# A change to a kernel

A Trainium2 kernel in Tile for eight cores. Each change is traced through the code before it is run; then its result is given, and at the end why.

## The inputs

From the reference program:

~~~python
D_MODEL = 2048
BATCH = 1
SEQ = 256
DEPTH = 2
SSD_HEADS = 32
SSD_HEAD_DIM = 64
SSD_WIDTH = SSD_HEADS * SSD_HEAD_DIM
SSD_STATE = 128
SSD_GROUPS = 4
SSD_CONV = 4
SSD_CHUNK = 128
SSD_CONV_DIM = SSD_WIDTH + 2 * SSD_GROUPS * SSD_STATE
DT_MIN = 0.001
DT_MAX = 0.1
SB_HEADS = 16
SB_HEAD_DIM = 128
SB_WIDTH = SB_HEADS * SB_HEAD_DIM
SB_BLOCK = 128
IN_DIM = SSD_WIDTH + SSD_CONV_DIM + SSD_HEADS + 3 * SB_WIDTH
MIX_WIDTH = SSD_WIDTH + SB_WIDTH
POOL_WINDOWS = (2, 4, 8, 16)
POOL_GROUP = D_MODEL // len(POOL_WINDOWS)
D_FF = 4 * D_MODEL
EPS = 1e-6
kernel_name = 'hybrid_ssd_stickbreak_pool_trunk'
_drawn_inputs = setup_float32
def setup_float32(seed: int = 0) -> dict:
    key = jax.random.key(0)
    ks = jax.random.split(key, 20)
    ne = (DEPTH + 1) // 2
    no = DEPTH // 2
    f32 = jnp.float32
    def normal(k, shape, s):
        return jax.random.normal(k, shape, f32) * s
    def gain(k, shape):
        return 1.0 + 0.02 * jax.random.normal(k, shape, f32)
    dt0 = jnp.exp(jax.random.uniform(ks[5], (ne, SSD_HEADS), f32, math.log(DT_MIN), math.log(DT_MAX)))
    return {
        'x': normal(ks[0], (BATCH, SEQ, D_MODEL), 1.0),
        'hyb_norm': gain(ks[1], (ne, D_MODEL)),
        'hyb_w_in': normal(ks[2], (ne, D_MODEL, IN_DIM), D_MODEL ** -0.5),
        'ssd_conv_w': normal(ks[3], (ne, SSD_CONV, SSD_CONV_DIM), SSD_CONV ** -0.5),
        'ssd_conv_b': normal(ks[4], (ne, SSD_CONV_DIM), 0.02),
        'ssd_dt_bias': dt0 + jnp.log(-jnp.expm1(-dt0)),
        'ssd_a_log': jnp.log(jax.random.uniform(ks[6], (ne, SSD_HEADS), f32, 1.0, 16.0)),
        'ssd_d': 1.0 + 0.1 * jax.random.normal(ks[7], (ne, SSD_HEADS), f32),
        'ssd_out_norm': gain(ks[8], (ne, SSD_WIDTH)),
        'sb_q_norm': gain(ks[9], (ne, SB_HEAD_DIM)),
        'sb_k_norm': gain(ks[10], (ne, SB_HEAD_DIM)),
        'hyb_w_out': normal(ks[11], (ne, MIX_WIDTH, D_MODEL), MIX_WIDTH ** -0.5),
        'pool_norm': gain(ks[12], (no, D_MODEL)),
        'pool_w': normal(ks[13], (no, len(POOL_WINDOWS), POOL_GROUP, POOL_GROUP), POOL_GROUP ** -0.5),
        'pool_b': normal(ks[14], (no, D_MODEL), 0.02),
        'pool_scale': gain(ks[15], (no, D_MODEL)),
        'mlp_norm': gain(ks[16], (DEPTH, D_MODEL)),
        'mlp_w_up': normal(ks[17], (DEPTH, D_MODEL, D_FF), D_MODEL ** -0.5),
        'mlp_w_down': normal(ks[18], (DEPTH, D_FF, D_MODEL), D_FF ** -0.5),
    }
def setup_float32(seed=0):
    import zlib
    import numpy as np
    out = dict(_drawn_inputs(seed))
    spreads = {}
    factors = {'ssd_conv_b': 3.349,
     'ssd_out_norm': 4.717,
     'sb_q_norm': 8.0,
     'sb_k_norm': 21.883,
     'pool_norm': 19.87,
     'pool_b': 15.188,
     'pool_scale': 17.9,
     'mlp_norm': 2.772}
    for name, (base, spread) in spreads.items():
        noise = np.random.default_rng([zlib.crc32(name.encode()), seed]).standard_normal(out[name].shape)
        drawn = base * np.exp(spread * noise) if base else spread * noise
        out[name] = __import__('jax').numpy.asarray(drawn.astype(out[name].dtype))
    for name, factor in factors.items():
        out[name] = (out[name] * factor).astype(out[name].dtype)
    return out
def setup_inputs():
    return {k: jnp.asarray(v).astype(jnp.bfloat16) for k, v in setup_float32(0).items()}
~~~

## The kernel

This version passes the check below. Lines that stand in the diff are not repeated here, as marked.

~~~python
import ml_dtypes
import numpy as np
from concourse import bass, mybir
ALL = ("core_a", "core_b", "hbm")
GR = [list(range(8))]
BF = mybir.dt.bfloat16
F32 = mybir.dt.float32
# ... lines 8 to 13 stand in the diff
        "mlp_norm": (None, ALL),
        "pool_norm": (None, ALL),
        "pool_b": (None, ALL),
        "pool_scale": (None, ALL),
        "ssd_out_norm": (None, ALL),
        "ssd_dt_bias": (None, ALL),
        "ssd_a_log": (None, ALL),
        "ssd_d": (None, ALL),
        "pool_w": (None, ("core_a", "core_b"), None, "hbm"),
        "mlp_w_up": (None, None, ALL),
        "mlp_w_down": (None, ALL, None),
    }
def const_tables():
    i = np.arange(128)
    ident = np.eye(128)
    uinc = (i[:, None] <= i[None, :]) * 1.0
    ustr = (i[:, None] < i[None, :]) * 1.0
    lstr = (i[:, None] > i[None, :]) * 1.0
    ones = np.ones((128, 128))
    c = np.concatenate([ident, uinc, ones, uinc, ustr, lstr], axis=1)
    pool = np.zeros((4, 128, 3, 128))
    for g, win in enumerate((2, 4, 8, 16)):
        t, tp = i[:, None], i[None, :]
        band = (t <= tp) & (t > tp - win)
        pool[g, :, 0, :] = band / np.minimum(tp + 1, win) - ident
        pool[g, :, 1, :] = band / win - ident
        pool[g, :, 2, :] = ((t - 128) > tp - win) / win
    pair = np.zeros((4, 128, 8))
    for g in range(4):
        pair[g, :, 2 * g : 2 * g + 2] = 1.0
    b = ml_dtypes.bfloat16
    return c.astype(b), pool.reshape(4, 128, 384).astype(b), pair.astype(b)
def kernel(tc, ins, outs):
    nc = tc.nc
    V, S, G, T = nc.vector, nc.scalar, nc.gpsimd, nc.tensor
    cst_np, pool_np, pair_np = const_tables()
    cst_d = nc.inline_tensor(cst_np, name="cst_tab")
    pool_d = nc.inline_tensor(pool_np, name="pool_tab")
    pair_d = nc.inline_tensor(pair_np, name="pair_tab")
    import contextlib
    with contextlib.ExitStack() as es:
# ... lines 55 to 70 stand in the diff
            nc.sync.dma_start(out=xt[h][:], in_=x[0, h * 128 : (h + 1) * 128, :])
        ident, uinc, ones = cst[:, 0:128], cst[:, 128:256], cst[:, 256:384]
        mask3 = cst[:, 128:512]
# ... lines 74 to 79 stand in the diff
            return w_in[0, :, bass.ds(idx * n + base, n)].rearrange("(k p) c -> p k c", p=128)
        w_xbc = wp.tile([128, 16, 512], BF, name="w_xbc")
        w_vz = wp.tile([128, 16, 516], BF, name="w_vz")
        w_vdt, w_z = w_vz[:, :, 0:260], w_vz[:, :, 260:516]
        w_qk = wp.tile([128, 16, 512], BF, name="w_qk")
        for kq in range(2):
            ks = slice(kq * 8, kq * 8 + 8)
            nc.sync.dma_start(out=w_xbc[:, ks, 0:256], in_=wcols(sp, 2048, 256)[:, ks, :])
            nc.sync.dma_start(out=w_xbc[:, ks, 256:384], in_=wcols(sp, 4096, 128, 2)[:, ks, :])
            nc.sync.dma_start(out=w_xbc[:, ks, 384:512], in_=wcols(sp, 4608, 128, 2)[:, ks, :])
        nc.sync.dma_start(out=w_vdt[:, :, 256:260], in_=wcols(sp, 5120, 4))
        nc.sync.dma_start(out=w_vdt[:, :, 0:256], in_=wcols(sp, 9248, 256))
        nc.sync.dma_start(out=w_z, in_=wcols(sp, 0, 256))
        nc.sync.dma_start(out=w_qk[:, :, 0:256], in_=wcols(sp, 5152, 256))
# ... lines 94 to 100 stand in the diff
        rowld(8, 4, cw[0, :, bass.ds((ap_ // 2) * 128 + 2048, 128)])
        rowld(12, 4, cw[0, :, bass.ds((ap_ // 2) * 128 + 2560, 128)])
        rowld(16, 2, rows2(cb[0, bass.ds(ap_ * 256, 256)]))
        rowld(18, 1, rows2(cb[0, bass.ds((ap_ // 2) * 128 + 2048, 128)]))
        rowld(19, 1, rows2(cb[0, bass.ds((ap_ // 2) * 128 + 2560, 128)]))
        rowld(20, 2, rows2(ins["ssd_out_norm"][0, :]))
        rowld(22, 1, rows2(ins["sb_q_norm"][0, :]))
        rowld(23, 1, rows2(ins["sb_k_norm"][0, :]))
# ... lines 109 to 156 stand in the diff
        def rsqrt_(out, in_, scale, eps):
            V.tensor_scalar(out=out, in0=in_, scalar1=scale, scalar2=eps, op0=OP.mult, op1=OP.add)
# ... lines 159 to 172 stand in the diff
                    T.transpose(tr[:, j, :], xt[h][:, k * 128 : (k + 1) * 128], ident)
                V.tensor_tensor(
                    out=hT[:, q * 8 : q * 8 + 8, h * 128 : (h + 1) * 128],
                    in0=tr[:],
# ... lines 177 to 192 stand in the diff
                o = dst_ps[:, h * 128 : (h + 1) * 128]
                T.matmul(o, lhsT=ones, rhs=hi[:], start=True, stop=False)
# ... lines 195 to 225 stand in the diff
                for k in range(kq * 8, kq * 8 + 8):
                    T.matmul(
                        pb[b][:], lhsT=w_xbc[:, k, b * 128 : b * 128 + 128], rhs=hT[:, k, :],
                        start=(k == 0), stop=(k == 15),
                    )
# ... lines 231 to 237 stand in the diff
                op0=OP.mult, op1=OP.add,
            )
            for tap in range(3):
                V.scalar_tensor_tensor(
                    out=acc[:], in0=xp[:, b, 1 + tap : 257 + tap], scalar=vc[:, w0 + tap : w0 + tap + 1], in1=acc[:],
# ... lines 243 to 250 stand in the diff
                T.matmul(
                    pv[:], lhsT=hT[:, k, h * 128 : h * 128 + 128], rhs=w_vdt[:, k, :], start=(k == 0), stop=(k == 15)
                )
            V.scalar_tensor_tensor(
# ... lines 255 to 263 stand in the diff
        V.scalar_tensor_tensor(out=dt[:], in0=dtr[:], scalar=0.0, in1=dta[:], op0=OP.max, op1=OP.add)
# ... lines 265 to 278 stand in the diff
                if sb == lb:
                    T.matmul(sg[:, h, :], lhsT=Lh[:, sb, h, :], rhs=uinc, start=True, stop=True)
                else:
                    T.matmul(sg[:, h, :], lhsT=Lh[:, 0, h, :], rhs=ones, start=True, stop=False)
                    T.matmul(sg[:, h, :], lhsT=Dh[:, h, :], rhs=uinc, start=False, stop=True)
            S.activation(out=E[:, i, :], in_=sg[:].rearrange("p a b -> p (a b)"), func=ACT.Exp)
# ... lines 285 to 299 stand in the diff
                T.transpose(xtp[:, b, :], xc[:, b, c * 128 : c * 128 + 128], ident)
            V.tensor_tensor(
                out=xdt[:, c, :].rearrange("p (a b) -> p a b", a=4),
                in0=xtp[:].rearrange("p a (q b) -> p (a q) b", q=2),
# ... lines 304 to 315 stand in the diff
        for h in range(4):
            b, q = h // 2, (h % 2) * 64
            hs = slice(h * 64, h * 64 + 64)
# ... lines 319 to 328 stand in the diff
            V.tensor_tensor(out=gT[:, b, :], in0=t1[:], in1=zs[:, b, :], op=OP.mult)
            S.activation(out=gsq[:, b, :], in_=gT[:, b, :], func=ACT.Square)
        gss_ps = ps_ms.tile([128, 2], F32, name="ms")
        for c in range(2):
            for b in range(2):
                T.matmul(
# ... lines 335 to 341 stand in the diff
                (r,) = cc.sems
                inc = cc.remote_dma_broadcast_einops(dst, src, remote_sem=r, repeat=pat)
                cc.wait_inc(r, inc, acquire=[dst])
        def reduce_cols(dst, src):
            with tc.collective(replica_groups=GR, shared_outs=[dst], shared_ins=[src], sems=1) as cc:
# ... lines 347 to 378 stand in the diff
                )
            V.tensor_scalar(
# ... lines 381 to 387 stand in the diff
            )
            qtp = ps_ms.tile([128, 4, 128], BF, name="ms")
            for i in range(4):
                T.transpose(qtp[:, i, :], qh[:, i, :], ident)
            for i in range(2):
                V.tensor_scalar(
                    out=qkT[:, 2 * i : 2 * i + 2, h * 128 : h * 128 + 128], in0=qtp[:, 2 * i : 2 * i + 2, :],
                    scalar1=qn[:, i : i + 1], scalar2=None, op0=OP.mult,
                )
        for a in range(2):
# ... lines 398 to 414 stand in the diff
            T.matmul(bt[:, 128:256], lhsT=lstr, rhs=s[:, 128:256], start=True, stop=False)
# ... lines 416 to 446 stand in the diff
        def send_norm(tag, h, xb, gcol):
# ... lines 448 to 493 stand in the diff
                for n in range(4):
                    for k in range(2 * kk, 2 * kk + 2):
                        T.matmul(
# ... lines 497 to 534 stand in the diff
                T.matmul(yp2[:], lhsT=mtab[:, 256:384], rhs=zb[0][:], start=False, stop=True)
            x3[h] = ct(f"x3_{h}", [128, 256], F32)
# ... lines 537 to 553 stand in the diff
~~~

## The check

Each version is built for the chip and then run in the instruction-level simulator with its race detector on. The run must end, and the outputs must be finite and agree with the reference within bounds. A version can fail by a data race, a semaphore race, a deadlock, NaN or inf, wrong values, a read of memory that it has not written, or a refusal by the build. The simulator fills memory that was never written with NaN and refuses most reads of bytes that still belong to an earlier tile. Tile gives a tile its slot at its first write; tiles of one tag take their slots in the order in which the code first writes them, while other ready work may be reordered; a deadlock over slots is found when the kernel is built.

## Change 1, to the kernel above

~~~diff
--- before.py
+++ after.py
@@ -8,6 +8,7 @@
 ACT = mybir.ActivationFunctionType
 OP = mybir.AluOpType
 EPS = 1e-6
+SYNC = mybir.DependencyInfo(mybir.DependencyClass.Sync, mybir.DependencyReason.DATA)
 D = 2048
 def input_shard_spec():
     return {
@@ -55,16 +56,22 @@
         wp = es.enter_context(tc.tile_pool(name="wp", bufs=1))
         cp = es.enter_context(tc.tile_pool(name="cp", bufs=1))
         tp = es.enter_context(tc.tile_pool(name="tp", bufs=2))
+        mx_es = contextlib.ExitStack()
+        mp = mx_es.enter_context(tc.tile_pool(name="mp", bufs=1))
+        mt = mx_es.enter_context(tc.tile_pool(name="mt", bufs=2))
         ps_dn = es.enter_context(tc.psum_pool(name="ps_dn", bufs=4))
         ps_up = es.enter_context(tc.psum_pool(name="ps_up", bufs=2))
         ps_ms = es.enter_context(tc.psum_pool(name="ps_ms", bufs=2))
+        S.preload_act_table_set("natural_log_exp_and_others")
+        def mc(name, shape, dt):
+            return mp.tile(shape, dt, name=name)
         def ct(name, shape, dt):
             return cp.tile(shape, dt, name=name)
         x = ins["x"]
-        xt = [ct(f"xt{h}", [128, D], BF) for h in range(2)]
+        xt = [tp.tile([128, D], BF, name="allx_m") for h in range(2)]
         cst = ct("cst", [128, 768], BF)
-        rows_h = ct("rows_h", [16, 128], BF)
-        rows_s = ct("rows_s", [30, 128], BF)
+        rows_h = mc("rows_h", [16, 128], BF)
+        rows_s = mc("rows_s", [30, 128], BF)
         nc.scalar.dma_start(out=rows_h[:], in_=ins["hyb_norm"][0, :].rearrange("(a b) -> a b", b=128))
         nc.scalar.dma_start(out=cst[:], in_=cst_d[:, :])
         for h in range(2):
@@ -74,6 +81,7 @@
         ustr, lstr = cst[:, 512:640], cst[:, 640:768]
         sp = nc.sync.partition_id()
         ap_ = nc.scalar.partition_id()
+        gp = nc.gpsimd.partition_id()
         w_in = ins["hyb_w_in"]
         def wcols(eng_pid, base, n, div=1):
             idx = eng_pid if div == 1 else eng_pid // div
@@ -94,7 +102,7 @@
         nc.sync.dma_start(out=w_qk[:, :, 256:512], in_=wcols(sp, 7200, 256))
         cw, cb = ins["ssd_conv_w"], ins["ssd_conv_b"]
         def rowld(r, n, ap):
-            nc.scalar.dma_start(out=rows_s[r : r + n, :], in_=ap)
+            (nc.scalar if r < 20 else nc.gpsimd).dma_start(out=rows_s[r : r + n, :], in_=ap)
         rows2 = lambda ap: ap.rearrange("(a b) -> a b", b=128)
         rowld(0, 4, cw[0, :, bass.ds(ap_ * 256, 128)])
         rowld(4, 4, cw[0, :, bass.ds(ap_ * 256 + 128, 128)])
@@ -109,48 +117,52 @@
         rowld(24, 2, rows2(ins["mlp_norm"][0, :]))
         rowld(26, 2, rows2(ins["mlp_norm"][1, :]))
         rowld(28, 2, rows2(ins["pool_norm"][0, :]))
-        sml = ct("sml", [128, 12], BF)
-        nc.scalar.dma_start(out=sml[:, 0:4], in_=ins["ssd_dt_bias"][0, :].partition_broadcast(128))
-        nc.scalar.dma_start(out=sml[:, 4:8], in_=ins["ssd_a_log"][0, :].partition_broadcast(128))
-        nc.scalar.dma_start(out=sml[:, 8:12], in_=ins["ssd_d"][0, :].partition_broadcast(128))
-        pair = ct("pair", [128, 8], BF)
-        nc.scalar.dma_start(out=pair[:], in_=pair_d[bass.ds(ap_ // 2, 1), :, :].rearrange("a p s -> (a p) s"))
+        sml = mc("sml", [128, 12], BF)
+        nc.gpsimd.dma_start(out=sml[:, 0:4], in_=ins["ssd_dt_bias"][0, :].partition_broadcast(128))
+        nc.gpsimd.dma_start(out=sml[:, 4:8], in_=ins["ssd_a_log"][0, :].partition_broadcast(128))
+        nc.gpsimd.dma_start(out=sml[:, 8:12], in_=ins["ssd_d"][0, :].partition_broadcast(128))
+        pair = mc("pair", [128, 8], BF)
+        nc.gpsimd.dma_start(out=pair[:], in_=pair_d[bass.ds(gp // 2, 1), :, :].rearrange("a p s -> (a p) s"))
+        hist = []
+        wdeps = {"n": 4, "after": None}
+        def wload(out, in_):
+            d = nc.sync.dma_start(out=out, in_=in_)
+            if len(hist) >= wdeps["n"]:
+                tc.add_manual_dep(d.ins, hist[-wdeps["n"]].ins.name, SYNC, reason="few in flight")
+            if wdeps["after"] is not None:
+                tc.add_manual_dep(d.ins, wdeps["after"].ins.name, SYNC, reason="behind the exchange")
+                wdeps["after"] = None
+            hist.append(d)
         w_out = wp.tile([128, 4, D], BF, name="w_out")
         wo = ins["hyb_w_out"]
-        nc.sync.dma_start(
-            out=w_out[:, 0:2, :], in_=wo[0, bass.ds(sp * 256, 256), :].rearrange("(k p) c -> p k c", p=128)
-        )
-        nc.sync.dma_start(
-            out=w_out[:, 2:4, :], in_=wo[0, bass.ds(sp * 256 + 2048, 256), :].rearrange("(k p) c -> p k c", p=128)
-        )
+        for k in range(2):
+            src = wo[0, bass.ds(sp * 256 + 2048 * k, 256), :].rearrange("(k p) c -> p k c", p=128)
+            for j in range(2):
+                wload(w_out[:, 2 * k + j, :], src[:, j, :])
         xo = ct("xo", [128, 2, 256], BF)
-        nc.sync.dma_start(out=xo[:], in_=x[0, :, bass.ds(sp * 256, 256)].rearrange("(h p) c -> p h c", p=128))
-        w_up = [None, None]
-        w_dn = [None, None]
-        def load_up(layer, names):
+        wload(xo[:], x[0, :, bass.ds(sp * 256, 256)].rearrange("(h p) c -> p h c", p=128))
+        w_up, w_dn = [[None] * 2, [None] * 2], [[None] * 2, [None] * 2]
+        def load_up(layer, q, pool, name):
             src = ins["mlp_w_up"][layer].rearrange("(k p) c -> p k c", p=128)
-            ts = []
-            for q in range(2):
-                t = wp.tile([128, 16, 512], BF, name=names[q])
-                nc.sync.dma_start(out=t[:], in_=src[:, :, q * 512 : q * 512 + 512])
-                ts.append(t)
-            return ts
-        def load_dn(layer, names):
+            w_up[layer][q] = t = pool.tile([128, 16, 512], BF, name=name)
+            for k in range(0, 16, 2):
+                wload(t[:, k : k + 2, :], src[:, k : k + 2, q * 512 : q * 512 + 512])
+        def load_dn(layer, q, pool, name):
             src = ins["mlp_w_down"][layer].rearrange("(k p) c -> p k c", p=128)
-            ts = []
-            for q in range(2):
-                t = wp.tile([128, 4, D], BF, name=names[q])
-                nc.sync.dma_start(out=t[:], in_=src[:, q * 4 : q * 4 + 4, :])
-                ts.append(t)
-            return ts
-        w_up[0] = load_up(0, ("w_up0a", "w_up0b"))
+            w_dn[layer][q] = t = pool.tile([128, 4, D], BF, name=name)
+            for k in range(4):
+                for n in range(2):
+                    wload(t[:, k, n * 1024 : n * 1024 + 1024], src[:, q * 4 + k, n * 1024 : n * 1024 + 1024])
+        load_up(0, 0, wp, "w_up0a")
+        load_up(0, 1, wp, "w_up0b")
         w_pl = wp.tile([128, 4, 256], BF, name="w_pl")
-        nc.sync.dma_start(out=w_pl[:], in_=ins["pool_w"][0, 0].rearrange("(k p) c -> p k c", p=128))
+        wload(w_pl[:], ins["pool_w"][0, 0].rearrange("(k p) c -> p k c", p=128))
         mtab = ct("mtab", [128, 384], BF)
-        nc.sync.dma_start(out=mtab[:], in_=pool_d[bass.ds(sp // 2, 1), :, :].rearrange("a p s -> (a p) s"))
+        wload(mtab[:], pool_d[bass.ds(sp // 2, 1), :, :].rearrange("a p s -> (a p) s"))
         plb = ct("plb", [128, 2, 256], BF)
-        nc.sync.dma_start(out=plb[:, 0, :], in_=ins["pool_b"][0, :].partition_broadcast(128))
-        nc.sync.dma_start(out=plb[:, 1, :], in_=ins["pool_scale"][0, :].partition_broadcast(128))
+        wload(plb[:, 0, :], ins["pool_b"][0, :].partition_broadcast(128))
+        wload(plb[:, 1, :], ins["pool_scale"][0, :].partition_broadcast(128))
+        load_dn(0, 0, wp, "w_xbc")
         def inv_sqrt(out, in_):
             S.activation(out=out, in_=in_, func=ACT.Ln)
             S.activation(out=out, in_=out, func=ACT.Exp, scale=-0.5)
@@ -159,14 +171,14 @@
             inv_sqrt(out, out)
         g_ps = ps_ms.tile([128, 16], BF, name="ms")
         T.transpose(g_ps[:], rows_h[:], ident[0:16, 0:16])
-        g_h = ct("g_h", [128, 16], F32)
+        g_h = mc("g_h", [128, 16], F32)
         V.tensor_copy(g_h[:], g_ps[:])
-        hT = ct("hT", [128, 16, 256], BF)
-        ss0 = ct("ss0", [128, 2], F32)
+        hT = mc("hT", [128, 16, 256], BF)
+        ss0 = mc("ss0", [128, 2], F32)
         junk = ct("junk", [128, 256], BF)
         junk2 = tp.tile([128, 8, 256], BF, name="po")
-        for h in range(2):
-            for q in range(2):
+        for q in range(2):
+            for h in range(2):
                 tr = ps_dn.tile([128, 8, 128], BF, name="dn")
                 for j in range(8):
                     k = q * 8 + j
@@ -177,16 +189,17 @@
                     in1=g_h[:, q * 8 : q * 8 + 8].unsqueeze(2).to_broadcast([128, 8, 128]),
                     op=OP.mult,
                 )
+        for h in range(2):
             S.activation(out=junk2[:].rearrange("p a b -> p (a b)"), in_=xt[h][:], func=ACT.Square, accum_out=ss0[:, h : h + 1])
-        rx = ct("rx", [128, 2], F32)
+        rx = mc("rx", [128, 2], F32)
         rsqrt_(rx[:], ss0[:], 1.0 / D, EPS)
-        epsx = ct("epsx", [128, 2], F32)
+        epsx = mc("epsx", [128, 2], F32)
         V.tensor_scalar(out=epsx[:], in0=ss0[:], scalar1=EPS / D, scalar2=EPS * EPS, op0=OP.mult, op1=OP.add)
         def row_bcast(dst_ps, col):
             for h in range(2):
-                hi = tp.tile([128, 128], BF, name="dg_hi")
-                lo = tp.tile([128, 128], BF, name="dg_lo")
-                df = tp.tile([128, 128], F32, name="dg_f")
+                hi = mt.tile([128, 128], BF, name="dg_hi")
+                lo = mt.tile([128, 128], BF, name="dg_lo")
+                df = mt.tile([128, 128], F32, name="dg_f")
                 V.tensor_scalar(out=df[:], in0=ident, scalar1=col[:, h : h + 1], scalar2=None, op0=OP.mult)
                 V.tensor_copy(hi[:], df[:])
                 V.tensor_sub(lo[:], df[:], hi[:])
@@ -195,31 +208,32 @@
                 T.matmul(o, lhsT=ones, rhs=lo[:], start=False, stop=True)
         rxb_ps = ps_ms.tile([128, 256], F32, name="ms")
         row_bcast(rxb_ps, rx)
-        rxb = ct("rxb", [128, 256], F32)
+        rxb = mc("rxb", [128, 256], F32)
         S.copy(rxb[:], rxb_ps[:])
         vr_ps = ps_ms.tile([128, 30], BF, name="ms")
         T.transpose(vr_ps[:], rows_s[:], ident[0:30, 0:30])
         vc = ct("vc", [128, 30], F32)
         V.tensor_copy(vc[:], vr_ps[:])
-        smf = ct("smf", [128, 12], F32)
+        smf = mc("smf", [128, 12], F32)
         V.tensor_copy(smf[:], sml[:])
-        dcol = ct("dcol", [128, 2], F32)
+        dcol = mc("dcol", [128, 2], F32)
         for b in range(2):
             for q in range(2):
                 V.tensor_copy(dcol[q * 64 : q * 64 + 64, b : b + 1], smf[q * 64 : q * 64 + 64, 8 + 2 * b + q : 9 + 2 * b + q])
-        nega = ct("nega", [128, 4], F32)
+        nega = mc("nega", [128, 4], F32)
         S.activation(out=nega[:], in_=smf[:, 4:8], func=ACT.Exp)
-        pair_f = ct("pair_f", [128, 8], F32)
+        pair_f = mc("pair_f", [128, 8], F32)
         V.tensor_copy(pair_f[:], pair[:])
         def silu(dst, src_f32, n, tag):
-            e = tp.tile([128, n], F32, name="e_" + tag)
+            e = mt.tile([128, n], F32, name="e_" + tag)
+            V.tensor_scalar(out=src_f32, in0=src_f32, scalar1=-80.0, scalar2=None, op0=OP.max)
             S.activation(out=e[:], in_=src_f32, func=ACT.Exp, scale=-1.0)
-            V.tensor_scalar(out=e[:], in0=e[:], scalar1=1.0, scalar2=None, op0=OP.add)
-            V.reciprocal(e[:], e[:])
+            S.activation(out=e[:], in_=e[:], func=ACT.Ln, bias=1.0)
+            S.activation(out=e[:], in_=e[:], func=ACT.Exp, scale=-1.0)
             V.tensor_tensor(out=dst, in0=e[:], in1=src_f32, op=OP.mult)
-        xp = ct("xp", [128, 4, 260], BF)
+        xp = mc("xp", [128, 4, 260], BF)
         V.memset(xp[:, :, 0:4], 0.0)
-        xc = ct("xc", [128, 4, 256], BF)
+        xc = mc("xc", [128, 4, 256], BF)
         pb = [ps_dn.tile([128, 256], F32, name="dn") for _ in range(4)]
         for kq in range(2):
             for b in range(4):
@@ -231,7 +245,7 @@
         wcol = {0: 0, 1: 4, 2: 8, 3: 12}
         for b in (2, 3, 0, 1):
             V.tensor_tensor(out=xp[:, b, 4:260], in0=pb[b][:], in1=rxb[:], op=OP.mult)
-            acc = tp.tile([128, 256], F32, name="cacc")
+            acc = mt.tile([128, 256], F32, name="cacc")
             w0 = wcol[b]
             V.tensor_scalar(
                 out=acc[:], in0=xp[:, b, 4:260], scalar1=vc[:, w0 + 3 : w0 + 4], scalar2=vc[:, 16 + b : 17 + b],
@@ -243,8 +257,8 @@
                     op0=OP.mult, op1=OP.add,
                 )
             silu(xc[:, b, :], acc[:], 256, "c")
-        vb = ct("vb", [128, 2, 256], BF)
-        dtr = ct("dtr", [128, 2, 4], F32)
+        vb = mc("vb", [128, 2, 256], BF)
+        dtr = mc("dtr", [128, 2, 4], F32)
         for h in range(2):
             pv = ps_up.tile([128, 260], F32, name="up")
             for k in range(16):
@@ -255,9 +269,9 @@
                 out=dtr[:, h, :], in0=pv[:, 256:260], scalar=rx[:, h : h + 1], in1=smf[:, 0:4], op0=OP.mult, op1=OP.add
             )
             S.activation(out=vb[:, h, :], in_=pv[:, 0:256], func=ACT.Copy, scale=rx[:, h : h + 1])
-        dta = ct("dta", [128, 2, 4], F32)
-        dt = ct("dt", [128, 2, 4], F32)
-        da = ct("da", [128, 2, 4], F32)
+        dta = mc("dta", [128, 2, 4], F32)
+        dt = mc("dt", [128, 2, 4], F32)
+        da = mc("da", [128, 2, 4], F32)
         S.activation(out=dta[:], in_=dtr[:], func=ACT.Abs)
         S.activation(out=dta[:], in_=dta[:], func=ACT.Exp, scale=-1.0)
         S.activation(out=dta[:], in_=dta[:], func=ACT.Ln, bias=1.0)
@@ -265,14 +279,14 @@
         V.scalar_tensor_tensor(
             out=da[:], in0=dt[:], scalar=-1.0, in1=nega[:].unsqueeze(1).to_broadcast([128, 2, 4]), op0=OP.mult, op1=OP.mult
         )
-        Lh = ct("Lh", [128, 2, 4, 128], BF)
-        Dh = ct("Dh", [128, 4, 128], BF)
+        Lh = mc("Lh", [128, 2, 4, 128], BF)
+        Dh = mc("Dh", [128, 4, 128], BF)
         for c in range(2):
             for h in range(4):
                 V.tensor_scalar(out=Lh[:, c, h, :], in0=lstr, scalar1=da[:, c, h : h + 1], scalar2=None, op0=OP.mult)
         for h in range(4):
             V.tensor_scalar(out=Dh[:, h, :], in0=ones, scalar1=da[:, 1, h : h + 1], scalar2=None, op0=OP.mult)
-        E = ct("E", [128, 3, 512], BF)
+        E = mc("E", [128, 3, 512], BF)
         for i, (sb, lb) in enumerate(((0, 0), (0, 1), (1, 1))):
             sg = ps_ms.tile([128, 4, 128], F32, name="ms")
             for h in range(4):
@@ -285,15 +299,15 @@
         cbp = ps_ms.tile([128, 3, 128], F32, name="ms")
         T.matmul(cbp[:, 0:2, :].rearrange("p a b -> p (a b)"), lhsT=xc[:, 2, 0:128], rhs=xc[:, 3, :], start=True, stop=True)
         T.matmul(cbp[:, 2, :], lhsT=xc[:, 2, 128:256], rhs=xc[:, 3, 128:256], start=True, stop=True)
-        cbm = ct("cbm", [128, 3, 128], BF)
+        cbm = mc("cbm", [128, 3, 128], BF)
         V.tensor_tensor(out=cbm[:].rearrange("p a b -> p (a b)"), in0=cbp[:].rearrange("p a b -> p (a b)"), in1=mask3, op=OP.mult)
-        W = ct("W", [128, 3, 4, 128], BF)
+        W = mc("W", [128, 3, 4, 128], BF)
         for i in range(3):
             V.tensor_tensor(
                 out=W[:, i, :, :], in0=E[:, i, :].rearrange("p (a b) -> p a b", a=4),
                 in1=cbm[:, i, :].unsqueeze(1).to_broadcast([128, 4, 128]), op=OP.mult,
             )
-        xdt = ct("xdt", [128, 2, 256], BF)
+        xdt = mc("xdt", [128, 2, 256], BF)
         for c in range(2):
             xtp = ps_ms.tile([128, 2, 128], BF, name="ms")
             for b in range(2):
@@ -304,12 +318,12 @@
                 in1=dt[:, c, :].unsqueeze(2).to_broadcast([128, 4, 64]),
                 op=OP.mult,
             )
-        zs = ct("zs", [128, 2, 256], BF)
+        zs = mc("zs", [128, 2, 256], BF)
         for b in range(2):
             pz = ps_dn.tile([128, 256], F32, name="dn")
             for k in range(16):
                 T.matmul(pz[:], lhsT=w_z[:, k, b * 128 : b * 128 + 128], rhs=hT[:, k, :], start=(k == 0), stop=(k == 15))
-            zr = tp.tile([128, 256], F32, name="zr")
+            zr = mt.tile([128, 256], F32, name="cacc")
             V.tensor_tensor(out=zr[:], in0=pz[:], in1=rxb[:], op=OP.mult)
             silu(zs[:, b, :], zr[:], 256, "c")
         yp = ps_dn.tile([128, 2, 256], F32, name="dn")
@@ -319,10 +333,10 @@
             T.matmul(yp[q : q + 64, b, 0:128], lhsT=xdt[:, 0, hs], rhs=W[:, 0, h, :], start=True, stop=True)
             T.matmul(yp[q : q + 64, b, 128:256], lhsT=xdt[:, 0, hs], rhs=W[:, 1, h, :], start=True, stop=False)
             T.matmul(yp[q : q + 64, b, 128:256], lhsT=xdt[:, 1, hs], rhs=W[:, 2, h, :], start=False, stop=True)
-        gT = ct("gT", [128, 2, 256], BF)
-        gsq = ct("gsq", [128, 2, 256], BF)
+        gT = mc("gT", [128, 2, 256], BF)
+        gsq = mc("gsq", [128, 2, 256], BF)
         for b in range(2):
-            t1 = tp.tile([128, 256], F32, name="cacc")
+            t1 = mt.tile([128, 256], F32, name="cacc")
             V.scalar_tensor_tensor(
                 out=t1[:], in0=xc[:, b, :], scalar=dcol[:, b : b + 1], in1=yp[:, b, :], op0=OP.mult, op1=OP.add
             )
@@ -335,7 +349,7 @@
                     gss_ps[:, c : c + 1], lhsT=gsq[:, b, c * 128 : c * 128 + 128], rhs=ones[:, 0:1],
                     start=(b == 0), stop=(b == 1),
                 )
-        gss = ct("gss", [128, 2], F32)
+        gss = mc("gss", [128, 2], F32)
         V.tensor_copy(gss[:], gss_ps[:])
         def gather(dst, src, pat="R p f -> S p R f"):
             with tc.collective(replica_groups=GR, shared_outs=[dst], sems=1) as cc:
@@ -347,32 +361,18 @@
                 (r,) = cc.sems
                 inc = cc.remote_dma_broadcast_einops(dst, src, remote_sem=r, reduce="R p S f -> S p f", op=OP.add)
                 cc.wait_inc(r, inc, acquire=[dst], acquire_for_writing=[src])
-        gsa = ct("gsa", [128, 8, 2], F32)
+        mT = ct("mT", [128, 4, 256], BF)
+        gsa = mc("gsa", [128, 8, 2], F32)
         gather(gsa[:], gss[:])
-        gsm = ct("gsm", [128, 2, 8], F32)
-        V.tensor_tensor(
-            out=gsm[:], in0=gsa[:].rearrange("p s h -> p h s"), in1=pair_f[:].unsqueeze(1).to_broadcast([128, 2, 8]),
-            op=OP.mult,
-        )
-        gr = ct("gr", [128, 2], F32)
-        V.reduce_sum(out=gr[:], in_=gsm[:], axis=mybir.AxisListType.X)
-        rsqrt_(gr[:], gr[:], 1.0 / 512, EPS)
-        grb_ps = ps_ms.tile([128, 256], F32, name="ms")
-        row_bcast(grb_ps, gr)
-        mT = ct("mT", [128, 4, 256], BF)
-        for b in range(2):
-            V.scalar_tensor_tensor(
-                out=mT[:, b, :], in0=gT[:, b, :], scalar=vc[:, 20 + b : 21 + b], in1=grb_ps[:], op0=OP.mult, op1=OP.mult
-            )
-        qn = ct("qn", [128, 2], F32)
+        qn = mc("qn", [128, 2], F32)
         V.tensor_scalar(out=qn[:, 0:1], in0=vc[:, 22:23], scalar1=128 ** -0.5, scalar2=None, op0=OP.mult)
         V.tensor_copy(qn[:, 1:2], vc[:, 23:24])
-        qkT = ct("qkT", [128, 4, 256], BF)
+        qkT = mc("qkT", [128, 4, 256], BF)
         for h in range(2):
             pq = ps_up.tile([128, 512], F32, name="up")
             for k in range(16):
                 T.matmul(pq[:], lhsT=hT[:, k, h * 128 : h * 128 + 128], rhs=w_qk[:, k, :], start=(k == 0), stop=(k == 15))
-            qs = tp.tile([128, 4], F32, name="qs")
+            qs = mt.tile([128, 4], F32, name="qs")
             for i in range(4):
                 S.activation(
                     out=junk[:, 0:128], in_=pq[:, i * 128 : i * 128 + 128], func=ACT.Square, accum_out=qs[:, i : i + 1]
@@ -381,7 +381,7 @@
                 out=qs[:], in0=qs[:], scalar1=1.0 / 128, scalar2=epsx[:, h : h + 1], op0=OP.mult, op1=OP.add
             )
             inv_sqrt(qs[:], qs[:])
-            qh = tp.tile([128, 4, 128], BF, name="qh")
+            qh = mt.tile([128, 4, 128], BF, name="qh")
             V.tensor_tensor(
                 out=qh[:], in0=pq[:].rearrange("p (a b) -> p a b", a=4), in1=qs[:].unsqueeze(2).to_broadcast([128, 4, 128]),
                 op=OP.mult,
@@ -398,17 +398,15 @@
             zp = ps_dn.tile([128, 384], F32, name="dn")
             T.matmul(zp[:, 0:256], lhsT=qkT[:, 2 + a, 0:128], rhs=qkT[:, a, :], start=True, stop=True)
             T.matmul(zp[:, 256:384], lhsT=qkT[:, 2 + a, 128:256], rhs=qkT[:, a, 128:256], start=True, stop=True)
-            l = tp.tile([128, 384], F32, name="sp_l")
+            l = mt.tile([128, 384], F32, name="e_c")
             S.activation(out=l[:], in_=zp[:], func=ACT.Abs)
             S.activation(out=l[:], in_=l[:], func=ACT.Exp, scale=-1.0)
             S.activation(out=l[:], in_=l[:], func=ACT.Ln, bias=1.0)
-            s = tp.tile([128, 384], BF, name="sp_s")
+            s = mt.tile([128, 384], BF, name="sp_s")
             V.scalar_tensor_tensor(out=s[:], in0=zp[:], scalar=0.0, in1=l[:], op0=OP.max, op1=OP.add)
-            for c in (0, 2):
-                G.tensor_tensor(
-                    out=s[:, c * 128 : c * 128 + 128], in0=s[:, c * 128 : c * 128 + 128], in1=ustr, op=OP.mult
-                )
-            lb = tp.tile([128, 384], F32, name="sp_b")
+            smask = s[:].rearrange("p (a b) -> p a b", a=3)[:, 0:3:2, :]
+            V.tensor_tensor(out=smask, in0=smask, in1=ustr.unsqueeze(1).to_broadcast([128, 2, 128]), op=OP.mult)
+            lb = mt.tile([128, 384], F32, name="cacc")
             V.scalar_tensor_tensor(out=lb[:], in0=zp[:], scalar=0.0, in1=l[:], op0=OP.min, op1=OP.subtract)
             bt = ps_dn.tile([128, 384], F32, name="dn")
             T.matmul(bt[:, 0:128], lhsT=lstr, rhs=s[:, 0:128], start=True, stop=True)
@@ -416,31 +414,42 @@
             T.matmul(bt[:, 128:256], lhsT=ones, rhs=s[:, 256:384], start=False, stop=True)
             T.matmul(bt[:, 256:384], lhsT=lstr, rhs=s[:, 256:384], start=True, stop=True)
             V.tensor_sub(lb[:], lb[:], bt[:])
-            w = tp.tile([128, 384], BF, name="sp_w")
+            w = mt.tile([128, 384], BF, name="sp_w")
             S.activation(out=w[:], in_=lb[:], func=ACT.Exp)
-            for c in (0, 2):
-                G.tensor_tensor(
-                    out=w[:, c * 128 : c * 128 + 128], in0=w[:, c * 128 : c * 128 + 128], in1=ustr, op=OP.mult
-                )
+            wmask = w[:].rearrange("p (a b) -> p a b", a=3)[:, 0:3:2, :]
+            last_v = V.tensor_tensor(out=wmask, in0=wmask, in1=ustr.unsqueeze(1).to_broadcast([128, 2, 128]), op=OP.mult)
             av = ps_ms.tile([128, 256], F32, name="ms")
             T.matmul(av[:, 0:128], lhsT=vb[:, 0, a * 128 : a * 128 + 128], rhs=w[:, 0:128], start=True, stop=True)
             T.matmul(av[:, 128:256], lhsT=vb[:, 0, a * 128 : a * 128 + 128], rhs=w[:, 128:256], start=True, stop=False)
-            T.matmul(av[:, 128:256], lhsT=vb[:, 1, a * 128 : a * 128 + 128], rhs=w[:, 256:384], start=False, stop=True)
-            S.copy(mT[:, 2 + a, :], av[:])
-        w_dn[0] = load_dn(0, ("w_xbc", "w_vz"))
-        w_up[1] = load_up(1, ("w_qk", "w_out"))
-        bsc = ct("bsc", [128, 256], F32)
-        G.tensor_tensor(out=bsc[:], in0=plb[:, 0, :], in1=plb[:, 1, :], op=OP.mult)
-        rs = {}
+            last_t = T.matmul(av[:, 128:256], lhsT=vb[:, 1, a * 128 : a * 128 + 128], rhs=w[:, 256:384], start=False, stop=True)
+            last_s = S.copy(mT[:, 2 + a, :], av[:])
+        with tc.issue_after(last_v.ins), tc.issue_after(last_t.ins), tc.issue_after(last_s.ins):
+            gsm = mc("gsm", [128, 2, 8], F32)
+            V.tensor_tensor(
+                out=gsm[:], in0=gsa[:].rearrange("p s h -> p h s"), in1=pair_f[:].unsqueeze(1).to_broadcast([128, 2, 8]),
+                op=OP.mult,
+            )
+            gr = mc("gr", [128, 2], F32)
+            V.reduce_sum(out=gr[:], in_=gsm[:], axis=mybir.AxisListType.X)
+            rsqrt_(gr[:], gr[:], 1.0 / 512, EPS)
+            grb_ps = ps_ms.tile([128, 256], F32, name="ms")
+            row_bcast(grb_ps, gr)
+            for b in range(2):
+                V.scalar_tensor_tensor(
+                    out=mT[:, b, :], in0=gT[:, b, :], scalar=vc[:, 20 + b : 21 + b], in1=grb_ps[:], op0=OP.mult, op1=OP.mult
+                )
+        mx_es.close()
+        dp = es.enter_context(tc.tile_pool(name="dp", bufs=1))
+        es.enter_context(tc.manual_schedule())
         def evac_and_reduce(tag, h, banks):
             po = tp.tile([128, 8, 256], BF, name="po")
             pof = po[:].rearrange("p a b -> p (a b)")
             for n in range(4):
                 o = pof[:, n * 512 : n * 512 + 512]
                 if n % 2 == 0:
+                    V.tensor_copy(o, banks[n][:])
+                else:
                     S.copy(o, banks[n][:])
-                else:
-                    V.tensor_copy(o, banks[n][:])
             dst = ct(f"rs_{tag}{h}", [128, 256], BF)
             reduce_cols(dst[:], po[:])
             return dst
@@ -448,46 +457,56 @@
             tr = ps_ms.tile([128, 2, 128], BF, name="ms")
             for j in range(2):
                 T.transpose(tr[:, j, :], xb[:, j * 128 : j * 128 + 128], ident)
-            xg = ct(f"xg_{tag}{h}", [128, 2, 128], BF)
+            xg = ct(f"xg_{tag}{h}", [128, 258], BF)
+            S.activation(out=junk[:, 0:256], in_=xb[:], func=ACT.Square, accum_out=xg[:, 256:258].bitcast(F32))
             V.tensor_tensor(
-                out=xg[:], in0=tr[:], in1=vc[:, gcol : gcol + 2].unsqueeze(2).to_broadcast([128, 2, 128]), op=OP.mult
-            )
-            ss = ct(f"ss_{tag}{h}", [128, 1], F32)
-            S.activation(out=junk[:, 0:256], in_=xb[:], func=ACT.Square, accum_out=ss[:])
-            allx = (
-                tp.tile([128, 8, 256], BF, name="allx_p") if tag == "p" else cp.tile([128, 8, 256], BF, name=f"xt{h}")
-            )
-            gather(allx[:], xg[:].rearrange("p a b -> p (a b)"))
-            alls = ct(f"alls_{tag}{h}", [128, 8, 1], F32)
-            gather(alls[:], ss[:])
+                out=xg[:, 0:256].rearrange("p (a b) -> p a b", a=2), in0=tr[:],
+                in1=vc[:, gcol : gcol + 2].unsqueeze(2).to_broadcast([128, 2, 128]), op=OP.mult,
+            )
+            allx = tp.tile([128, 8, 258], BF, name="allx_" + ("p" if tag == "p" else "m"))
+            gather(allx[:].bitcast(F32), xg[:].bitcast(F32))
+            return allx
+        def mean_sq(tag, h, allx):
             tot = ct(f"tot_{tag}{h}", [128, 1], F32)
-            V.reduce_sum(out=tot[:], in_=alls[:].rearrange("p a b -> p (a b)"), axis=mybir.AxisListType.X)
+            V.reduce_sum(out=tot[:], in_=allx[:, :, 256:258].bitcast(F32).rearrange("p a b -> p (a b)"), axis=mybir.AxisListType.X)
             V.tensor_scalar(out=tot[:], in0=tot[:], scalar1=1.0 / D, scalar2=EPS, op0=OP.mult, op1=OP.add)
-            return allx, tot
-        def mlp(layer, h, allx):
+            return tot
+        def mlp(layer, h, allx, hooks):
+            def hook(i):
+                for fn in hooks.get(i, ()):
+                    fn()
             u = tp.tile([128, 8, 128], BF, name="u")
+            first = None
             for g in range(2):
                 pu = ps_up.tile([128, 4, 128], F32, name="up")
                 for f in range(4):
-                    c0 = f * 128
+                    hook(g * 4 + f)
                     for k in range(16):
-                        T.matmul(
-                            pu[:, f, :], lhsT=w_up[layer][g][:, k, c0 : c0 + 128],
+                        m = T.matmul(
+                            pu[:, f, :], lhsT=w_up[layer][g][:, k, f * 128 : f * 128 + 128],
                             rhs=allx[:, k // 2, (k % 2) * 128 : (k % 2) * 128 + 128], start=(k == 0), stop=(k == 15),
                         )
+                        marks.setdefault((layer, h, g * 4 + f), m)
                 r = tp.tile([128, 4, 128], BF, name="r")
                 S.activation(out=r[:], in_=pu[:], func=ACT.Relu)
                 V.tensor_tensor(out=u[:, g * 4 : g * 4 + 4, :], in0=r[:], in1=r[:], op=OP.mult)
             banks = [ps_dn.tile([128, 512], F32, name="dn") for _ in range(4)]
             for g in range(2):
                 for n in range(4):
+                    hook(8 + g * 4 + n)
                     for k in range(g * 4, g * 4 + 4):
                         T.matmul(
                             banks[n][:], lhsT=u[:, k, :], rhs=w_dn[layer][g][:, k % 4, n * 512 : n * 512 + 512],
                             start=(k == 0), stop=(k == 7),
                         )
             return banks
-        x1, al1, r1 = [None] * 2, [None] * 2, [None] * 2
+        marks = {}
+        x1, x2, x3 = [None] * 2, [None] * 2, [None] * 2
+        al1, alp, al3, tot1, tot3, red, zb = ([None] * 2 for _ in range(7))
+        bsc = ct("bsc", [128, 256], F32)
+        V.tensor_tensor(out=bsc[:], in0=plb[:, 0, :], in1=plb[:, 1, :], op=OP.mult)
+        vp = V.partition_id()
+        own = V.snap((vp // 2) * 2)
         for h in range(2):
             banks = [ps_dn.tile([128, 512], F32, name="dn") for _ in range(4)]
             for kk in range(2):
@@ -497,38 +516,37 @@
                             banks[n][:], lhsT=mT[:, k, h * 128 : h * 128 + 128], rhs=w_out[:, k, n * 512 : n * 512 + 512],
                             start=(k == 0), stop=(k == 3),
                         )
-            red = evac_and_reduce("a", h, banks)
+            red[h] = evac_and_reduce("a", h, banks)
+        def after_mixer(h):
             xb = ct(f"x1b{h}", [128, 256], BF)
-            V.tensor_add(xb[:], xo[:, h, :], red[:])
+            V.tensor_add(xb[:], xo[:, h, :], red[h][:])
+            al1[h] = send_norm("a", h, xb, 24)
             x1[h] = ct(f"x1_{h}", [128, 256], F32)
-            G.tensor_add(x1[h][:], xo[:, h, :], red[:])
-            al1[h], r1[h] = send_norm("a", h, xb, 24)
-        x2, x3, alp, rp, al3, r3 = ([None] * 2 for _ in range(6))
-        zb = [None] * 2
-        for h in range(2):
-            banks = mlp(0, h, al1[h])
-            red = evac_and_reduce("b", h, banks)
+            V.tensor_add(x1[h][:], xo[:, h, :], red[h][:])
+        def after_mlp0(h):
             ri = ct(f"ri1_{h}", [128, 1], F32)
-            V.reciprocal(ri[:], r1[h][:])
+            V.reciprocal(ri[:], tot1[h][:])
             xb = ct(f"x2b{h}", [128, 256], BF)
-            V.scalar_tensor_tensor(out=xb[:], in0=red[:], scalar=ri[:], in1=x1[h][:], op0=OP.mult, op1=OP.add)
+            V.scalar_tensor_tensor(out=xb[:], in0=red[h][:], scalar=ri[:], in1=x1[h][:], op0=OP.mult, op1=OP.add)
+            alp[h] = send_norm("p", h, xb, 28)
             x2[h] = ct(f"x2_{h}", [128, 256], F32)
-            V.scalar_tensor_tensor(out=x2[h][:], in0=red[:], scalar=ri[:], in1=x1[h][:], op0=OP.mult, op1=OP.add)
-            G.tensor_add(x2[h][:], x2[h][:], bsc[:])
-            alp[h], rp[h] = send_norm("p", h, xb, 28)
-            vp = V.partition_id() if h == 0 else vp
+            V.scalar_tensor_tensor(out=x2[h][:], in0=red[h][:], scalar=ri[:], in1=x1[h][:], op0=OP.mult, op1=OP.add)
+            V.tensor_add(x2[h][:], x2[h][:], bsc[:])
+        zps = [None] * 2
+        def pool_z(h):
             xg = ct(f"xgrp{h}", [128, 2, 256], BF)
-            V.tensor_copy(xg[:], alp[h][:, bass.ds((vp // 2) * 2, 2), :])
-            rr = ct(f"rr{h}", [128, 1], F32)
-            inv_sqrt(rr[:], rp[h][:])
-            zp = ps_ms.tile([128, 256], F32, name="ms")
+            V.tensor_copy(xg[:], alp[h][:, bass.ds(own, 2), 0:256])
+            rr = mean_sq("p", h, alp[h])
+            inv_sqrt(rr[:], rr[:])
+            zps[h] = ps_ms.tile([128, 256], F32, name="ms")
             for k in range(4):
                 T.matmul(
-                    zp[:], lhsT=xg[:, k // 2, (k % 2) * 128 : (k % 2) * 128 + 128], rhs=w_pl[:, k, :],
+                    zps[h][:], lhsT=xg[:, k // 2, (k % 2) * 128 : (k % 2) * 128 + 128], rhs=w_pl[:, k, :],
                     start=(k == 0), stop=(k == 3),
                 )
             zb[h] = ct(f"zb{h}", [128, 256], BF)
-            V.tensor_scalar(out=zb[h][:], in0=zp[:], scalar1=rr[:], scalar2=None, op0=OP.mult)
+            V.tensor_scalar(out=zb[h][:], in0=zps[h][:], scalar1=rr[:], scalar2=None, op0=OP.mult)
+        def pool_y(h):
             yp2 = ps_ms.tile([128, 256], F32, name="ms")
             T.matmul(yp2[:], lhsT=mtab[:, h * 128 : h * 128 + 128], rhs=zb[h][:], start=True, stop=(h == 0))
             if h == 1:
@@ -537,17 +555,41 @@
             V.tensor_tensor(out=x3[h][:], in0=yp2[:], in1=plb[:, 1, :], op=OP.mult)
             xb3 = ct(f"x3b{h}", [128, 256], BF)
             V.tensor_add(xb3[:], x3[h][:], x2[h][:])
-            G.tensor_add(x3[h][:], x3[h][:], x2[h][:])
-            al3[h], r3[h] = send_norm("c", h, xb3, 26)
-        for h in range(2):
-            if h == 0:
-                w_dn[1] = load_dn(1, ("w_up0a", "w_up0b"))
-            banks = mlp(1, h, al3[h])
-            red = evac_and_reduce("d", h, banks)
+            V.tensor_add(x3[h][:], x3[h][:], x2[h][:])
+            x3b[h] = xb3
+        x3b = [None] * 2
+        def pool_send(h):
+            al3[h] = send_norm("c", h, x3b[h], 26)
+        def gate(key):
+            wdeps["after"] = marks[key]
+        def w2():
+            gate((0, 0, 3))
+            wdeps["n"] = 3
+            load_dn(0, 1, wp, "w_vz")
+            load_up(1, 0, wp, "w_qk")
+            load_dn(1, 0, dp, "w_dn1a")
+            load_up(1, 1, wp, "w_out")
+            load_dn(1, 1, dp, "w_dn1b")
+        after_mixer(0)
+        banks = mlp(0, 0, al1[0], {1: [lambda: after_mixer(1)], 4: [w2]})
+        red[0] = evac_and_reduce("b", 0, banks)
+        tot1[0] = mean_sq("a", 0, al1[0])
+        chain = lambda h: {5: [lambda: after_mlp0(h)], 9: [lambda: pool_z(h)], 10: [lambda: pool_y(h)], 11: [lambda: pool_send(h)]}
+        banks = mlp(0, 1, al1[1], chain(0))
+        red[1] = evac_and_reduce("b", 1, banks)
+        tot1[1] = mean_sq("a", 1, al1[1])
+        banks = mlp(1, 0, al3[0], chain(1))
+        def finish(h):
             ri = ct(f"ri3_{h}", [128, 1], F32)
-            V.reciprocal(ri[:], r3[h][:])
+            V.reciprocal(ri[:], tot3[h][:])
             x4 = ct(f"x4_{h}", [128, 256], BF)
-            V.scalar_tensor_tensor(out=x4[:], in0=red[:], scalar=ri[:], in1=x3[h][:], op0=OP.mult, op1=OP.add)
+            V.scalar_tensor_tensor(out=x4[:], in0=red[h][:], scalar=ri[:], in1=x3[h][:], op0=OP.mult, op1=OP.add)
             fin = tp.tile([128, 8, 256], BF, name="allx_p")
             gather(fin[:], x4[:])
             nc.sync.dma_start(out=outs[0][0, h * 128 : (h + 1) * 128, :], in_=fin[:].rearrange("p a b -> p (a b)"))
+        red[0] = evac_and_reduce("d", 0, banks)
+        tot3[0] = mean_sq("c", 0, al3[0])
+        banks = mlp(1, 1, al3[1], {8: [lambda: finish(0)]})
+        red[1] = evac_and_reduce("d", 1, banks)
+        tot3[1] = mean_sq("c", 1, al3[1])
+        finish(1)
~~~

### Trace

1. Hunks in order.
 - `SYNC` is defined; pools `mp` (1) and `mt` (2) are opened under `mx_es`; an activation table is preloaded; `xt` moves to tag `allx_m` of `tp`.
 - `rows_s` rows from 20, `sml` and `pair` load from gpsimd, with `gp`.
 - `wload` splits the weight loads, with manual edges through `hist`; `load_dn(0, 0, wp, "w_xbc")` moves ahead of the mixer.
 - The `hT` loops swap; mixer tiles move to `mp`/`mt`; `silu` becomes clamp, Exp, Ln, Exp.
 - `zr` and `lb` take tag `cacc`, `l` takes `e_c`; masks move from G to V over two blocks.
 - The `gsm`..`mT[:, b]` block moves behind `issue_after`; `mx_es` closes; `dp` opens; manual schedule starts.
 - `xg` and `allx` are widened to 258, carrying the sum of squares; tail work becomes hooks in `mlp`; `finish` closes each half.

2. Loads on gpsimd. `rowld(20, 2, ...)` onward uses fixed sources, so `ap_` is not read on another engine. `pair` indexes with `gp`, obtained from `nc.gpsimd`. Neither side casts, and the queue accepts plain copies. Rows 0..29 are all still written: 0-19 by scalar, 20-29 by gpsimd, before `T.transpose(vr_ps[:], rows_s[:], ...)`. Closed.

3. `load_dn(0, 0, wp, "w_xbc")` is written before the matmuls that read `w_xbc`. Could it overwrite live weights? It makes a new tile of that tag with `bufs=1`; a tile gets its slot at first write, and the old tile's release depends on all its accessors, including the `pb` matmuls. Does that deadlock? The readers need `hT` and the earlier sync loads, none of which depends on the new DMA. Its manual edges run to `hist[-4]`, an older load. The next sync loads of new weights are in `w2`, long after. Sizes: 16·512·2 = 16384 and 4·2048·2 = 16384 bytes. Closed.

4. Edge direction. `tc.add_manual_dep(d.ins, hist[-wdeps["n"]].ins.name, ...)` names the later load first. The similar `issue_after` adds an edge to the given instruction from each one that its block traces on that instruction's engine, so "from" is the waiting side. Load 5 waits for load 1, and so on; no cycle. `gate((0, 0, 3))` reads `marks[(0, 0, 3)]`: `w2` runs at hook 4, after f=3 of g=0 has called `marks.setdefault`. The key exists and that matmul needs no load of `w2`.

5. Order of Python names. `w_dn[0][1]` is set by `w2` at hook 4 and first read at hook index 12. `w_up[1][*]` and `w_dn[1][*]` are set there too, before `mlp(1, 0, ...)`. `w_out` as a tag is rewritten after the mixer's output matmuls, `w_vz` and `w_qk` after their mixer readers. 16384 bytes fits the 16512 of `w_vz`. `tot1[0]` and `red[0]` are set before `chain(0)` runs. `al3[0]` is set at hook 11 of `mlp(0, 1)`, before `mlp(1, 0, al3[0], ...)`; `al3[1]` at hook 11 of `mlp(1, 0)`. `finish(0)` runs at hook 8 of `mlp(1, 1)`, after `tot3[0]` and `red[0]` of "d". `x3b` is assigned before any hook fires. All present.

6. Slots of `allx_m`, two: xt0, xt1, al1[0], al1[1], al3[0], al3[1]. al3[0] waits for the last read of al1[0], `mean_sq("a", 0, ...)`, which precedes `mlp(0, 1)` in the text. al3[1] waits for `mean_sq("a", 1, ...)`, which precedes `mlp(1, 0)`. `allx_p`: alp[0], alp[1], fin0, fin1; `pool_z(0)` has copied alp[0] before fin0. No tile waits on work behind it.

7. In-order queues under the manual schedule. At hook 5 of `mlp(0, 1)` PE waits for transposes of `xb`, which wait for V and for reduce "b0"; that reduce needs copies written before the loop. Hook 9 waits for gather "p0", fed at hook 5. Hook 11 waits for `yp2` of hook 10. The PSUM tag `ms` goes tr, zps, yp2, tr over two slots: the third needs the first read by `xg`, already earlier on V. `chain(1)` repeats this. The four `dn` banks of a new `mlp` wait for `evac_and_reduce` of the previous one, written earlier. Every core issues collectives in the same text order. No cycle.

8. Packed gather. `xg` holds 256 bf16 and one fp32 at byte 512; as F32 it is 129 wide. `allx` is 8·258 bf16, so 8·129 fp32, with rows of 516 bytes; the sums sit at 516R+512, a multiple of 4. The Trainium skill requires the operand start at a multiple of the element size (SBUF page), which holds. S writes columns 256:258, V writes 0:256, and the gather reads both. The accumulator is fp32. `mean_sq` views [128,8,1] with step 129 and merges a unit dim; arithmetic gives eight values 129 apart. How the view library treats the unit dim is not printed.

9. Shared tags in `mt`. `cacc` in order: four `acc`, two `zr`, two `t1`, two `lb`. lb0 waits for t1(0), which needs `yp` and `zs`, none of it dependent on `lb`. `e_c`: six `silu`, two `l`, each released by the line after it. Slot size is the maximum, 384·4 = 1536 bytes.

10. `silu` values. The clamp at -80 gives exp(80) ≈ 5.5e34, finite in fp32. For large x, e goes to 0, ln(1) = 0, factor 1. No inf.

11. Mask. `smask` with `0:3:2` is blocks 0 and 2, the same as `for c in (0, 2)`. V waits on its own prior write through Tile's semaphores. Shapes [128,2,128] agree.

12. `issue_after` block. `last_t` needs `w`, hence `last_v`; `last_s` needs `last_t`. Block instructions depend on these, none the other way. `grb_ps` needs an `ms` slot freed by av0's copy. `mT[:, 0:2]` is written before the output matmuls at k=0. `gsa` is gathered earlier and read here.

13. Tiles after `mx_es.close()`. Names used later: `vc`, `junk`, `mT`, `xo`, `plb`, `mtab`, `bsc`, `cst` views, all `cp`; the weight tiles are `wp` or `dp`. No `mc` or `mt` tile is read later. `row_bcast` and `silu` are not called again. `dp` takes the closed space, and its first load is gated behind mlp matmuls that follow all mixer work through `mT`.

14. Space in bytes per partition. wp: 16384·5 + 16512 + 2048 = 100480. tp: 8256+8256+8192+4096+2048 = 30848. cp: about 27860. mp: 31520. mt: 13344. Sum about 204050, against about 208 KiB; padding of small tiles to 32 bytes adds under 1.5 KiB. After the close, dp needs 32768: about 191960. PSUM is 4+2+2 = 8 banks. Fits.

15. Pool index. `own = V.snap((vp // 2) * 2)` is 0..6, and `bass.ds(own, 2)` stays within 8. The snapshot is used on V, its own engine. `xb` for the pool still leaves out `bsc`, and x2 gains it only after the send, matching the old arithmetic.

16. Weighing. No fault survives. The riskiest accesses are the early load into `w_xbc`, closed by the release depending on every reader, and the fp32 view in `mean_sq`, which depends on an unprinted view rule. A pass is forecast; the residual risk lies in a build refusal or a slot order unseen here.

Verdict before the run: it passes the check (chance of passing: 75 in 100).

### Result

The version passed the check.

## Why change 1 passed

A near version produced NaN or inf:

~~~text
concourse.bass_interp.WorkerFailure: Worker process crashed during simulation: 3 (exit code 1), 4 (exit code 1), 5 (exit code 1), 6 (exit code 1), 8 (exit code 1)
Worker 3 raised bass_rust.NonfiniteError: xg_a0_834 has 1 nan elements, 0.0030281007751937986%
(The other workers' errors are in this exception's `raised`, and on stderr.)
~~~

From that version to this one:

~~~diff
--- before.py
+++ after.py
@@ -465,5 +465,5 @@
             )
             allx = tp.tile([128, 8, 258], BF, name="allx_" + ("p" if tag == "p" else "m"))
-            gather(allx[:], xg[:])
+            gather(allx[:].bitcast(F32), xg[:].bitcast(F32))
             return allx
         def mean_sq(tag, h, allx):
~~~

`xg` is one bf16 tile holding two kinds of data: columns 0:256 are bf16, and 256:258 are one fp32 sum of squares written through `xg[:, 256:258].bitcast(F32)`. The danger is reading that fp32 as two bf16 values. Its low 16 bits are arbitrary mantissa bits, and they can form a bf16 NaN although the sum is finite.

`gather(allx[:].bitcast(F32), xg[:].bitcast(F32))` prevents it. Each partition is read as 129 fp32 values: 128 pairs of bf16 and the sum. In a little-endian pair the odd bf16 element supplies the fp32 exponent, so finite inputs give a finite fp32, and the sum is read as written. `mean_sq` reads it through the same dtype.

The near version differs only in `gather(allx[:], xg[:])`. Worker 3 reports 1 NaN element in `xg_a0_834`, 0.0030281…%, which is 1/33024 = 1/(128·258), the count in bf16 elements. The message does not give the column, but the version that passed does. A NaN in columns 0:256 would still have been read as bf16 by the matmuls through `rhs=allx[...]`, and a NaN in the high half would mean a sum that is not finite in fp32, so the NaN was in the low half of the sum. The rule, that finiteness is judged in the dtype of the access, comes from the two runs together: `xg` is a bf16 tile in both, and only the view that the gather reads differs. Both views span the same bytes; the near version on a chip is not run.

The trace in hindsight. Step 8 came nearest: "As F32 it is 129 wide" names the view, but it tests alignment and never asks what a bf16 read of the sum would show. Step 9's "each released by the line after it" is false for `l`, which `s` and then `lb` both read. Step 13's "its first load is gated" holds only indirectly: `wdeps["after"]` puts the edge on the first `w_vz` load and is then cleared, and the first `dp` load is the 17th in `w2`, ordered behind it by the sync queue. Step 14's "about 27860" recounts to 27576 from printed tiles, so about 203770 and 191670; both still fit. The pass settles step 16's doubt about the `mean_sq` view. Step 4 inferred the direction of the manual edges from `issue_after`; the opposite direction would make an earlier load wait for a later one on the same queue, so the pass bears the inference out.

To carry over. When a change packs an fp32 value into a bf16 tile, check that every access covering those bytes, copies and collectives included, uses a dtype under which they are finite: a checker that tests values in the access dtype can find a NaN in half of a finite fp32.
